# A change to a kernel

A Trainium2 kernel in raw Bass. Each change is traced through the code before it is run; then its result is given, and at the end why.

## The inputs

From the reference program:

~~~python
D_MODEL = 1024
BATCH = 1
SEQ = 1024
DEPTH = 2
DEC_BATCH = 8
DEC_SEQ = 4
PAST_LEN = 2048
PAGE_SIZE = 128
N_EVEN = (DEPTH + 1) // 2
N_ODD = DEPTH // 2
H_A = 4
DK_A = D_MODEL // 16
DV_A = D_MODEL // 8
CHUNK_RET = 128
H_B = 4
DH_B = D_MODEL // 16
DV_B = 2 * DH_B
Q_BLOCK = 128
H_C = 4
DK_C = D_MODEL // 8
DV_C = D_MODEL // 4
GATE_RANK = 16
GATE_TAU = 16.0
CHUNK_GLA = 64
D_FF = ((8 * D_MODEL // 3 + 127) // 128) * 128
CONV_W = 3
ROPE_THETA = 10000.0
EPS = 1e-6
AB_WIDTHS = (H_A * DK_A, H_A * DK_A, H_A * DV_A, H_A * DV_A, H_B * 2 * DH_B, H_B * 2 * DH_B, H_B * DV_B)
MIX_AB = H_A * DV_A + H_B * DV_B
C_WIDTHS = (H_C * DK_C, H_C * DK_C, H_C * DV_C, H_C * DV_C, GATE_RANK)
MIX_C = H_C * DV_C
kernel_name = 'hybrid_retention_diffattn_gla_convffn_step'
~~~

The reference program's inputs, by name, type and shape:

~~~text
x_prompt: float32 [1, 1024, 1024]
x_sample: float32 [8, 4, 1024]
cache_k: float32 [1, 160, 128, 4, 128]
cache_v: float32 [1, 160, 128, 4, 128]
state_ret: float32 [1, 8, 4, 64, 128]
state_gla: float32 [1, 8, 4, 128, 256]
state_conv: float32 [2, 8, 2, 5632]
page_table: int32 [8, 16]
c_prompt: float32 [1, 1024]
c_sample: float32 [8, 1024]
w_ada: float32 [2, 1024, 6144]
b_ada: float32 [2, 6144]
g_pre_mix: float32 [2, 1024]
g_post_mix: float32 [2, 1024]
g_pre_ffn: float32 [2, 1024]
g_post_ffn: float32 [2, 1024]
w_in_ab: float32 [1, 1024, 3072]
w_out_ab: float32 [1, 1024, 1024]
lam_q1: float32 [1, 64]
lam_k1: float32 [1, 64]
lam_q2: float32 [1, 64]
lam_k2: float32 [1, 64]
g_diff: float32 [1, 128]
w_in_c: float32 [1, 1024, 3088]
w_gate_c: float32 [1, 16, 512]
b_gate_c: float32 [1, 512]
g_gla: float32 [1, 256]
w_out_c: float32 [1, 1024, 1024]
w_up: float32 [2, 1024, 5632]
conv_w: float32 [2, 3, 5632]
conv_b: float32 [2, 5632]
w_down: float32 [2, 2816, 1024]
~~~

## The kernel

This version passes the check below. Parts that the changes do not touch are left out, as marked.

~~~python
from contextlib import ExitStack
import numpy as np
import concourse.bass as bass
from concourse import mybir
F32 = mybir.dt.float32
F32R = mybir.dt.float32r
I32 = mybir.dt.int32
ALU = mybir.AluOpType
ACT = mybir.ActivationFunctionType
AX = mybir.AxisListType
LN_EXP = "natural_log_exp_and_others"
P = 128
D = 1024
KB = D // P
SEQ = 1024
NB = 8
NS = 4
TS = NB * NS
T = SEQ + TS
# ... lines 20 to 22 left out
CH = 128
NCH = SEQ // CH
TILES = NCH + 1
H = 4
# ... lines 27 to 41 left out
    at, n = {}, 0
# ... lines 43 to 46 left out
        at[name] = (n, n + w)
# ... lines 48 to 57 left out
class Kit:
    def __init__(self, nc, stack, tag, spare=None):
        self.nc, self.stack, self.tag, self.spare, self.used = nc, stack, tag, spare, 0
    def sb(self, name, shape, dt=F32):
        n = int(np.prod(shape[1:]))
        if self.spare is not None and dt != F32R and self.used + n <= self.spare.shape[1]:
            view = self.spare[0:shape[0], self.used:self.used + n]
            self.used += n
            if dt != F32:
                view = view.bitcast(dt)
            names = "abcd"[:len(shape) - 1]
            return view.rearrange(f"p ({' '.join(names)}) -> p {' '.join(names)}",
                                  **dict(zip(names[1:], shape[2:]))) if len(shape) > 2 else view
        return self.stack.enter_context(self.nc.sbuf_tensor(f"{self.tag}_{name}", shape, dt))
# ... lines 72 to 74 left out
    def sem(self, name):
        Kit.taken.append(self.nc.alloc_semaphore(f"{self.tag}_{name}"))
        return Kit.taken[-1]
# ... lines 78 to 84 left out
        self.eng, self.sem, self.n, self.base = eng, sem, 0, 0
# ... lines 86 to 106 left out
        block = stack.enter_context(nc.Block())
        @block.sync
        def _(sp):
            sp.dma_start(g.const[:], consts).then_inc(landed, 16)
            sp.dma_start(g.vec[:], vecs).then_inc(landed, 16)
            for i, v in enumerate(g.lam_in):
                sp.dma_start(lam_rows[:, i, :], v.to_broadcast([P, 64])).then_inc(landed, 16)
        @block.vector
        def _(dve):
            nc.vector.memset(g.ones[:], 1.0)
            nc.vector.memset(g.eps[:], EPS)
            dve.wait_ge(landed, 96)
            chain = Seq(dve, ch)
            for i in range(2):
                chain.link(nc.vector.tensor_tensor(prod[:, i, :], lam_rows[:, 2 * i, :], lam_rows[:, 2 * i + 1, :],
                                                   ALU.mult))
            chain.link(nc.vector.tensor_reduce(out=dots[:], in_=prod[:], axis=AX.X, op=ALU.add))
            gd = g.vcol("g_diff")
            chain.link(nc.vector.tensor_scalar(gd, gd, 1.0 - LAM_INIT, None, ALU.mult))
            dve.wait_ge(ex, 1)
            chain.link(nc.vector.tensor_tensor(g.lam[:, 0:1], exps[:, 0:1], exps[:, 1:2], ALU.subtract))
            chain.link(nc.vector.tensor_scalar(g.lam[:, 1:2], g.lam[:, 0:1], LAM_INIT, -1.0, ALU.add, ALU.mult))
        @block.scalar
        def _(act):
            act.wait_ge(ch, 3)
            nc.scalar.activation(exps[:], dots[:], ACT.Exp).then_inc(ex, 1)
# ... lines 133 to 190 left out
def stage_modulation(nc, g, w_ada, cT_dram, n_units):
    with ExitStack() as stack:
        k = Kit(nc, stack, "ada")
        cT = k.sb("cT", [P, KB, C9])
        c_in, zeroed, silu, dv = k.sem("c_in"), k.sem("zeroed"), k.sem("silu"), k.sem("dv")
        ada = Modulation(nc, g, k, w_ada, 0)
        block = stack.enter_context(nc.Block())
        @block.sync
        def _(sp):
            sp.dma_start(cT[:], cT_dram).then_inc(c_in, 16)
            for n in range(n_units):
                if n >= 2:
                    sp.wait_ge(ada.multiplied, n - 1)
                ada.load(sp, n, n % 2)
        @block.scalar
        def _(act):
            ada.start_scalar(act)
            act.wait_ge(c_in, 16)
            act.wait_ge(zeroed, 1)
            nc.scalar.activation(g.silu_c[:, :, 0:C9], cT[:], ACT.Silu).then_inc(silu, 1)
            for n in range(n_units):
                ada.take(act, n)
        @block.tensor
        def _(pe):
            ada.start_tensor(pe)
            pe.wait_ge(silu, 1)
            for n in range(n_units + 1):
                if n < n_units:
                    ada.multiply(pe, n, n % 2, 16 * (n // 2 + 1))
                if n:
                    ada.turn(pe, n - 1)
        @block.vector
        def _(dve):
            nc.vector.memset(g.silu_c[:], 0.0).then_inc(zeroed, 1)
            ada.start_vector(dve)
            for n in range(n_units):
                ada.add(dve, n)
            dve.wait_ge(ada.added, n_units + 1)
            ada.finish(Seq(dve, dv), 0, range(n_units * BA // KB))
# ... lines 230 to 247 left out
        block = stack.enter_context(nc.Block())
# ... lines 249 to 258 left out
        at = {}
# ... lines 260 to 309 left out
        def _(sp):
            for n in range(NP):
                sp.dma_start(x[n][:], x_in[:, :, n * W:(n + 1) * W]).then_inc(x_landed[n], 16)
            if y is not None:
                for n in range(NP):
                    sp.wait_ge(dv, at[("x", n)])
                    sp.dma_start(x_out[:, :, n * W:(n + 1) * W], x[n][:]).then_inc(x_stored, 16)
                sp.wait_ge(x_stored, 16 * NP)
# ... lines 318 to 357 left out
        def _(pe):
            for j in range(len(jobs)):
                pe.wait_ge(squared, j + 1)
                if j >= NSL:
                    pe.wait_ge(logged, j - NSL + 1)
                for b in range(KB):
                    last = nc.tensor.matmul(ss[j % NSL][:, 0:W], g.ones[:], sq[j % NSL][:, b, :],
                                            start=(b == 0), stop=(b == KB - 1))
                last.then_inc(summed, 1)
        if pre is not None:
            @block.gpsimd
            def _(pool):
                for n in range(NP):
                    pool.wait_ge(scaled, n + 1)
                    nc.gpsimd.tensor_tensor(piece(g.ahi, n), hf[n % NSL][:], bc(g.ones[:, 0:1, None], [P, KB, W]),
                                            ALU.mult).then_inc(hid, 1)
# ... lines 374 to 411 left out
        block = stack.enter_context(nc.Block())
        @block.sync
        def _(sp):
            for u in range(2):
                sp.dma_start(st[u][:], w[u]).then_inc(landed[u], 16)
            with sp.Fori(1, n_units // 2) as i:
                for u in range(2):
                    sp.wait_ge(made, i * 2 + (u - 1))
                    sp.dma_start(st[u][:], w[i * 2 + u]).then_inc(landed[u], 16)
        @block.gpsimd
        def _(pool):
            split_units(nc, pool, g, n_units // 2, st, hi, lo, landed, made, used,
                        lambda i, u: i * 2 + (u + 1), pc)
        @block.tensor
        def _(pe):
            pe.sem_inc(used, 2)
            with pe.Fori(0, n_units // 2) as i:
                for u in range(2):
                    pe.wait_ge(made, i * 2 + (u + 1))
                    pe.wait_ge(taken, i * 2 + (u + 1))
                    for n in range(NT):
                        last = three_passes(nc, acc[u][:, n, 0:TT],
                                            lambda kk: hi[u][:, kk * P:(kk + 1) * P],
                                            lambda kk: lo[u][:, kk * P:(kk + 1) * P],
                                            lambda kk: third(g.ahi, n)[:, kk, :],
                                            lambda kk: third(g.alo, n)[:, kk, :], KB)
                    last.then_inc(used, 1)
        @block.vector
        def _(dve):
            split_first(nc, None, dve, st, hi, lo, landed, made, pc)
# ... lines 442 to 459 left out
class State:
    def __init__(self, nc, stack):
        def sb(name, shape, dt=F32):
            return stack.enter_context(nc.sbuf_tensor(name, shape, dt))
# ... lines 464 to 469 left out
    def col(self, name):
        return cols(self.const, name)
# ... lines 472 to 480 left out
def stage_project(nc, g, tag, spare, w, rotated, plain, dst, w_ada=None, ada_first=0):
    (n_rot, rot_out), (n_plain, plain_out) = rotated, plain
    passes = n_rot + n_plain
    with ExitStack() as stack:
# ... lines 485 to 505 left out
        block = stack.enter_context(nc.Block())
# ... lines 507 to 509 left out
        def _(sp):
            for u in range(2):
                sp.dma_start(st[u][:], w[u]).then_inc(landed[u], 16)
            with sp.Fori(1, passes) as i:
                for u in range(2):
                    sp.wait_ge(made, i * 2 + (u - 1))
                    sp.dma_start(st[u][:], w[i * 2 + u]).then_inc(landed[u], 16)
        @block.gpsimd
        def _(pool):
            split_units(nc, pool, g, passes, st, hi, lo, landed, made, summed,
                        lambda i, u: i * DEPTH + (u + 1) * TILES, pc)
# ... lines 521 to 600 left out
        def _(act):
# ... lines 602 to 609 left out
            def finish(i, rotate):
# ... lines 611 to 613 left out
                for q in range(DEPTH):
# ... lines 615 to 621 left out
                    if not rotate:
                        act.wait_ge(summed, i * DEPTH + (q + 1 + DEPTH))
                        act.wait_ge(stored[q % NR], (i * (DEPTH // NR) + (q // NR + 1)) * 16)
                        nc.scalar.activation(res[q % NR][0:r], acc[q % NR][0:r, 0:GW], ACT.Copy).then_inc(ready, 1)
# ... lines 626 to 629 left out
                    if rotate:
                        act.wait_ge(turned, i * DEPTH + (q + 1 + NR))
                        nc.scalar.activation(dst[:, bass.ds(i * 4 + 2 * u, 2), t * P:t * P + r],
                                             turn[q % 2][:, :, 0:r], ACT.Copy).then_inc(copied, 1)
# ... lines 634 to 649 left out
def stage_tail(nc, g, tag, l, gated, weights, gate, w_out, w, y, x_in, x_mid, x_out, conv_in, conv_out, room,
# ... lines 651 to 663 left out
    with ExitStack() as stack:
# ... lines 665 to 690 left out
        bank = k.ps("acc", [P, 8, 512])
# ... lines 692 to 702 left out
        tap, prod, lod, zeroed = k.sem("tap"), k.sem("prod"), k.sem("lo"), k.sem("zeroed")
# ... lines 704 to 711 left out
        block = stack.enter_context(nc.Block())
        def S(u):
# ... lines 714 to 795 left out
        def _(pool):
            pool.wait_ge(m.t_made, 2 * NT)
            for n in range(NT):
                pool.wait_ge(m.x_stored[n], 16)
            nc.gpsimd.memset(y[:], 0.0).then_inc(zeroed, 1)
        @block.tensor
        def _(pe):
# ... lines 803 to 876 left out
            thirds(S(0), 0, (1,)).then_inc(first_done, 1)
# ... lines 878 to 885 left out
            thirds(S(0), 0, (2,)).then_inc(used, 1)
            thirds(S(1), 1, (2,)).then_inc(used, 1)
            pe.wait_ge(up_taken, 1)
            thirds(S(2), 0, (2,)).then_inc(used, 1)
# ... lines 890 to 973 left out
        def _(act):
            nc.scalar.preload_act_table_set(LN_EXP)
            def round_unit(u, i=0):
                act.wait_ge(landed[u % 2], i * 48 + 16 * (u // 2 + 1))
                act.wait_ge(used, i * 6 + (u + 1))
                nc.scalar.activation(hi[u % NSL][:], st[u % 2][:], ACT.Copy).then_inc(rounded, 1)
# ... lines 980 to 993 left out
            def head_hi(j):
                act.wait_ge(h_mixed, j + 1)
                nc.scalar.activation(pair(g.ahi, j), pair(y, j), ACT.Copy).then_inc(h_hi, 1)
# ... lines 997 to 1112 left out
            nc.scalar.activation(up[0][:, 2:2 + T01].rearrange("p (n t) -> p n t", n=2), acc[0][:, 0:2, 0:TT],
                                 ACT.Copy).then_inc(first_taken, 1)
# ... lines 1115 to 1117 left out
            def hidden(n, j, first, used_a, used_b, down_used, rounds, odd, i=0):
                for x in range(2):
# ... lines 1120 to 1129 left out
                    nc.scalar.activation(samples(up[x])[:, None, :, 0:2], cin[:, bass.ds(c, 1), :, :],
                                         ACT.Copy).then_inc(up_taken, 1)
# ... lines 1132 to 1148 left out
                nc.scalar.activation(ghi[j][:, SEQ:T].rearrange("p (b t) -> p b t", t=NS),
                                     samples(cv[0])[:, :, 2:], ACT.Copy).then_inc(hid, 1)
# ... lines 1151 to 1193 left out
            def next_first(q):
# ... lines 1195 to 1197 left out
                nc.scalar.activation(third(y, n)[:, u, :], bank[:, q % 6, 0:TT], ACT.Copy).then_inc(n_taken, 1)
# ... lines 1199 to 1231 left out
        def _(dve):
# ... lines 1233 to 1445 left out
            dve.wait_ge(zeroed, 1)
            with dve.Fori(1, PAIRS - 1) as i:
# ... lines 1448 to 1473 left out
QA, QB, KA, KBK = 0, 2, 6, 8
# ... lines 1475 to 1477 left out
def load_pages(sp, ids, q, cache):
    return [sp.value_load(ids[0:1, bass.ds(q * NPG + j, 1)], min_val=0, max_val=cache.shape[0] - 1) for j in range(NPG)]
def load_page(sp, cache, page, order, dst, j):
    return sp.dma_start(dst[:, j:j + 1], cache[bass.ds(page, 1)].rearrange(order))
def stage_retention(nc, g, qkT, rot, val, o, state_in, state_out, sstate_out, pages, ids, cache_k, kt):
    with ExitStack() as stack:
        k = Kit(nc, stack, "ret")
# ... lines 1485 to 1492 stand in the diff
        ps_s = [k.ps(f"ps_s{z}", [P, H, CH]) for z in range(2)]
# ... lines 1494 to 1500 stand in the diff
        def v_src(at, n):
            return val[VA_GROUP:VA_GROUP + 2, at, :].rearrange("g p f -> p g f")
        @block.sync
        def _(sp):
            def load(z, at):
                sp.dma_start(v[z][:].rearrange("p (g h) e -> p g (h e)", g=2), v_src(at, CH)).then_inc(v_in[z], 16)
                sp.dma_start(kn[z][:], rot[KA_GROUP, at, :]).then_inc(v_in[z], 16)
            for z in range(2):
                load(z, slice(z * CH, (z + 1) * CH))
            with sp.Fori(1, NCH // 2) as i:
                for z in range(2):
                    sp.wait_ge(deltaed, i * 2 + (z + 1))
                    load(z, bass.ds(i * 2 * CH + z * CH, CH))
            sp.wait_ge(stated, NCH + 1)
            sp.dma_start(state_out, S[:]).then_inc(state_stored, 16)
            sp.wait_ge(state_stored, 16)
        @block.scalar
        def _(act):
            act.sem_inc(copied, 2)
            with act.Fori(0, NCH // 2) as i:
                for z in range(2):
# ... lines 1522 to 1527 stand in the diff
                                         ACT.Copy).then_inc(copied, 1)
        @block.tensor
        def _(pe):
# ... lines 1531 to 1540 stand in the diff
                for z in range(2):
                    score(i, z)
                for z in range(2):
                    pe.wait_ge(v_in[z], i * 32 + 32)
                    pe.wait_ge(masked, i * 2 + (z + 1))
                    pe.wait_ge(stated, i * 2 + (z + 1))
# ... lines 1547 to 1553 stand in the diff
                        last = nc.tensor.matmul(ps_d[64 * (h % 2):64 * (h % 2) + 64, 0, (h // 2) * DV:(h // 2 + 1) * DV],
                                                ks[z][:, h * 64:(h + 1) * 64], v[z][:, h, :], start=True, stop=True)
# ... lines 1556 to 1563 stand in the diff
            with dve.Fori(0, NCH // 2) as i:
                for z in range(2):
# ... lines 1566 to 1576 stand in the diff
                                            bc(g.col("deck")[:, :, None], [P, H, 64]), ALU.mult)
                    dve.wait_ge(scored, i * 2 + (z + 3))
                    nc.vector.tensor_tensor(sm[z][:], ps_s[z][:], g.col("decay").rearrange("p (h i) -> p h i", h=H),
                                            ALU.mult).then_inc(masked, 1)
                for z in range(2):
                    dve.wait_ge(deltaed, i * 2 + (z + 3))
                    for b in range(2):
                        last = nc.vector.scalar_tensor_tensor(
                            out=S[:, b, :], in0=S[:, b, :], scalar=g.col("decc")[:, b:b + 1],
                            in1=ps_d[:, 0, b * DV:(b + 1) * DV], op0=ALU.mult, op1=ALU.add)
                    last.then_inc(stated, 1)
    with ExitStack() as stack:
# ... lines 1589 to 1591 left out
        zeroed = k.sem("zeroed")
        kn = k.sb("kn", [TS, 256])
        ks = k.sb("ks", [P, 256])
        qz = k.sb("qz", [P, H, TS])
        qd = k.sb("qd", [P, H, TS])
        sm = k.sb("sm", [TS, H, TS])
        ss = k.sb("ss", [P, NB, 2, DV])
        ps_s = k.ps("ps_s", [TS, H, TS])
        ps_o = k.ps("ps_o", [P, H, TS])
        ps_d = k.ps("ps_d", [P, 2, NB, DV])
        landed, out_done, ids_in, keys_in = (k.sem(x) for x in ("landed", "out_done", "ids_in", "keys_in"))
        qready, scored, masked, summed, deltaed, stated, dv = (
            k.sem(x) for x in ("qready", "scored", "masked", "summed", "deltaed", "stated", "dv"))
        block = stack.enter_context(nc.Block())
        @block.sync
        def _(sp):
            sp.dma_start(v[:].rearrange("p (g h) e -> p g (h e)", g=2),
                         val[VA_GROUP:VA_GROUP + 2, SEQ:T, :].rearrange("g p f -> p g f")).then_inc(landed, 16)
            sp.dma_start(kn[:], rot[KA_GROUP, SEQ:T, :]).then_inc(landed, 16)
            sp.dma_start(ss[:], state_in).then_inc(landed, 16)
            sp.dma_start(ids[:], pages.rearrange("b p -> (b p)")[None, :]).then_inc(ids_in, 16)
            sp.wait_ge(ids_in, 16)
            for j, page in enumerate(load_pages(sp, ids, 0, cache_k)):
                load_page(sp, cache_k, page, "o p h k -> p o h k", kt[j // GP], j % GP).then_inc(keys_in, 16)
            sp.wait_ge(stated, 1)
            sp.dma_start(sstate_out, ss[:]).then_inc(out_done, 16)
            sp.wait_ge(out_done, 16)
            sp.wait_ge(keys_in, 16 * NPG)
        @block.gpsimd
        def _(pool):
            for x in (ks, vm):
                nc.gpsimd.memset(x[:], 0.0).then_inc(zeroed, 1)
        @block.tensor
        def _(pe):
            pe.wait_ge(qready, 1)
            for h in range(H):
                last = nc.tensor.matmul(ps_s[:, h, :], qkT[:, KA + h // 2, SEQ:T], qz[:, h, :], start=True, stop=True)
            last.then_inc(scored, 1)
            pe.wait_ge(landed, 48)
            pe.wait_ge(masked, 1)
# ... lines 1632 to 1644 left out
        def _(dve):
# ... lines 1646 to 1649 left out
            last.then_inc(qready, 1)
            dve.wait_ge(qready, 1)
            nc.vector.tensor_tensor(qd[:], qz[:], g.col("sdecq").rearrange("p (h i) -> p h i", h=H), ALU.mult)
            dve.wait_ge(landed, 48)
            dve.wait_ge(zeroed, 2)
            nc.vector.tensor_tensor(ks[0:TS].rearrange("p (h d) -> p h d", h=H), kn[:].rearrange("p (h d) -> p h d", h=H),
                                    bc(g.col("sdeck")[0:TS, :, None], [TS, H, 64]), ALU.mult)
            for b in range(NB):
                nc.vector.tensor_scalar(vm[0:TS, :, b, :], v[:], g.col("bmask")[0:TS, b:b + 1], None, ALU.mult)
            dve.wait_ge(scored, 1)
            nc.vector.tensor_tensor(sm[:], ps_s[:], g.col("sdecay")[0:TS].rearrange("p (h i) -> p h i", h=H),
                                    ALU.mult).then_inc(masked, 1)
            dve.wait_ge(deltaed, 1)
            for b in range(2):
                last = nc.vector.scalar_tensor_tensor(out=ss[:, :, b, :], in0=ss[:, :, b, :],
                                                      scalar=g.col("sdecc")[:, b:b + 1], in1=ps_d[:, b, :, :],
# ... lines 1666 to 1668 left out
        def _(act):
            act.wait_ge(summed, 1)
            nc.scalar.activation(o[:, 0:H, SEQ:T], ps_o[:], ACT.Copy)
# ... lines 1672 to 1674 left out
        block = stack.enter_context(nc.Block())
        @block.sync
        def _(sp):
            for dst, src in pairs:
                sp.dma_start(dst, src).then_inc(stored, 16)
            sp.wait_ge(stored, 16 * len(pairs))
def stage_attention(nc, g, qkT, cache_k, cache_v, ids, kt, val, o):
    SC = 64 ** -0.5
    STEPS = 2 * NCH
    G = PG
    ROWS = 2 * H * NS
    SPP = NB * NCH // (H * NCH)
    SEQS = 2 * SPP
    WIN = STEPS // SEQS
    BT = 4
# ... lines 1690 to 1696 stand in the diff
        mx, nm, sums, rs = (k.sb(x, [P, 2]) for x in ("mx", "nm", "sums", "rs"))
        ps_s = k.ps("ps_s", [P, 2, SEQ])
# ... lines 1699 to 1705 stand in the diff
        vn = k.sb("vn", [NS, H * DV])
        cqz = k.sb("cqz", [P, H * (ROWS + 2 * NS)])
        ckn = k.sb("ckn", [P, H, NS])
        cp = k.sb("cp", [P, GP * PAGE])
        cpn = k.sb("cpn", [P, NS])
# ... lines 1711 to 1722 left out
        c_zeroed, c_qready, c_scored, c_maxed, c_exped, c_sums, c_turned, c_pready = (
            k.sem(f"c_{x}") for x in ("zeroed", "qready", "scored", "maxed", "exped", "sums", "turned", "pready"))
        c_diff, c_rexp, c_weighted, c_summed, c_wcol, c_scaled, c_picked, c_copied, c_dv = (
            k.sem(f"c_{x}") for x in ("diff", "rexp", "weighted", "summed", "wcol", "scaled", "picked", "copied", "dv"))
        block = stack.enter_context(nc.Block())
        W_COL, PICK = slice(0, 1), 16
        NEW_T, M_ROW, S_ROW, NEW = slice(0, P), slice(P, 2 * P), slice(2 * P, 3 * P), slice(3 * P, 3 * P + NS)
        def batches(s):
            return s % NCH // BT + 1
        PASS_BT = sum(batches(s) for s in range(STEPS))
        def batch_at(s):
            return sum(batches(x) for x in range(s))
        def new_cols(i, r):
            return bass.ds(i * (SEQS * NS) + (SEQ + r * NS), NS)
        @block.sync
        def _(sp):
# ... lines 1739 to 1741 left out
            def values(q, page):
                sp.wait_ge(c_summed, q + 1)
                sp.dma_start(vn[:].rearrange("t (g f) -> t g f", g=2), val[VB_GROUP:VB_GROUP + 2,
                             bass.ds(q * NS + SEQ, NS), :].rearrange("g t f -> t g f")).then_inc(vn_in, 16)
# ... lines 1746 to 1748 left out
                sp.sem_inc(k_in[n], 16 * GP)
            values(0, load_pages(sp, ids, 0, cache_v))
            with sp.Fori(1, NB) as q:
                page = load_pages(sp, ids, q, cache_k)
                sp.wait_ge(c_scored, q + 1)
# ... lines 1754 to 1774 stand in the diff
            pe.sem_inc(turned, PASS_BT)
            pe.sem_inc(summed, STEPS)
            pe.sem_inc(c_scored, 1)
# ... lines 1778 to 1792 stand in the diff
                pe.wait_ge(aready, i * PASS_BT + (batch_at(s) + c + 1))
                for j in range(c * BT, min(c * BT + BT, s % NCH + 1)):
                    last = nc.tensor.transpose(ps_t[:, j % BT, :], p[s % 3][:, j * CH:(j + 1) * CH], g.ident())
                last.then_inc(turned, 1)
            def product(i, s):
                u, qb = divmod(s, NCH)
                if qb == 0:
                    pe.wait_ge(v_in[u], i * 16 + 16)
                pe.wait_ge(aready, i * PASS_BT + (batch_at(s + 1) + 1))
                pe.wait_ge(copied, i * STEPS + (s + 1))
                for j in range(qb + 1):
                    last = nc.tensor.matmul(ps_o[:, 0:CH], v[u][:, j, :], aT[s % 2][:, j, :],
                                            start=(j == 0), stop=(j == qb))
# ... lines 1806 to 1841 left out
                nc.tensor.matmul(bank_b[n * ROWS:(n + 1) * ROWS, :], cpnT[:, n * ROWS:(n + 1) * ROWS], vn[:],
                                 start=False, stop=True).then_inc(c_summed, 1)
            def cached_picks(i, r):
                pe.wait_ge(c_scaled, i * SEQS + (r + 2))
                for h in range(H):
# ... lines 1847 to 1853 stand in the diff
                    if 2 <= s < STEPS + 2:
                        for c in range(batches(s - 2)):
                            turn(i, s - 2, c)
                    if s < STEPS:
                        (cached_scores, cached_turns, cached_products, cached_picks)[s % WIN](i, s // WIN)
# ... lines 1859 to 1861 left out
        def _(dve):
            start = Seq(dve, c_zeroed)
            start.link(nc.vector.memset(cqz[:], 0.0))
            maps = g.col("maps")[0:1]
# ... lines 1866 to 1868 left out
            def masked_max(i, s):
                qb = s % NCH
                L = (qb + 1) * CH
                for m in range(2):
                    link = i * (LINKS * STEPS) + (LINKS * s + 2 * m)
                    diag = ps_s[:, m, qb * CH:L]
                    dve.wait_ge(scored, i * (2 * STEPS) + (2 * s + m + 5))
                    nc.vector.tensor_tensor(diag, diag, g.col("causal"), ALU.add).then_inc(dv, 1)
                    dve.wait_ge(dv, link + 1)
                    nc.vector.tensor_reduce(out=mx[:, m:m + 1], in_=ps_s[:, m, 0:L], axis=AX.X, op=ALU.max)\
                        .then_inc(dv, 1)
                    dve.wait_ge(dv, link + 2)
                    dve.wait_ge(exped, i * (2 * STEPS) + (2 * s + m + 1))
                    nc.vector.tensor_scalar(nm[:, m:m + 1], mx[:, m:m + 1], -SC, None, ALU.mult).then_inc(maxed, 1)
            def mix(i, s):
                L = (s % NCH + 1) * CH
                link = i * (LINKS * STEPS) + (LINKS * s + 4)
                dve.wait_ge(exped, i * (2 * STEPS) + (2 * s + 4))
# ... lines 1887 to 1889 left out
                mine = p[s % 3][:, 0:L]
                nc.vector.tensor_scalar(mine, mine, rs[:, 0:1], None, ALU.mult).then_inc(dv, 1)
                dve.wait_ge(dv, link + 3)
                nc.vector.scalar_tensor_tensor(out=mine, in0=p2[:, 0:L], scalar=rs[:, 1:2], in1=mine, op0=ALU.mult, op1=ALU.add).then_inc(mixed, 1)
# ... lines 1894 to 1960 left out
        def _(act):
            act.sem_inc(exped, 2)
# ... lines 1963 to 1966 left out
            def exps(i, s):
                L = (s % NCH + 1) * CH
# ... lines 1969 to 1973 left out
                if s:
                    act.wait_ge(mixed, i * STEPS + s)
                for m in range(2):
                    act.wait_ge(maxed, i * (2 * STEPS) + (2 * s + m + 1))
                    nc.scalar.activation((p[s % 3], p2)[m][:, 0:L], ps_s[:, m, 0:L], ACT.Exp, scale=SC,
                                         bias=nm[:, m:m + 1], accum_out=sums[:, m:m + 1]).then_inc(exped, 1)
            def take_turned(i, s, c):
                act.wait_ge(turned, i * PASS_BT + (PASS_BT + batch_at(s) + c + 1))
                if c == 0:
                    act.wait_ge(summed, i * STEPS + (s + 1 + STEPS - 2))
                n = min(BT, s % NCH + 1 - c * BT)
                nc.scalar.activation(aT[s % 2][:, c * BT:c * BT + n, :], ps_t[:, 0:n, :], ACT.Copy).then_inc(aready, 1)
            def take_product(i, s):
                u, qb = divmod(s, NCH)
                act.wait_ge(summed, i * STEPS + (s + 1 + STEPS))
                nc.scalar.activation(o[:, bass.ds(i * 2 + (H + u), 1), qb * CH:(qb + 1) * CH], ps_o[:, None, 0:CH],
                                     ACT.Copy).then_inc(copied, 1)
# ... lines 1991 to 1995 left out
            def cached_take(i, r):
                act.wait_ge(c_turned, i * SEQS + (r + 2))
                nc.scalar.activation(cpT[:].rearrange("p j r -> p (j r)"), bank_a[:], ACT.Copy)
                nc.scalar.activation(cpnT[:], bank_b[0:NS, NEW_T], ACT.Copy).then_inc(c_pready, 1)
                act.wait_ge(c_diff, i * SEQS + (r + 1))
                nc.scalar.activation(erow[:], erow[:], ACT.Exp, scale=SC).then_inc(c_rexp, 1)
            def cached_scale(i, r):
                act.wait_ge(c_wcol, i * SEQS + (r + 2))
                act.wait_ge(c_summed, i * SEQS + (r + 2))
                nc.scalar.activation(os_[:], bank_b[:], ACT.Copy, scale=cw[:]).then_inc(c_scaled, 1)
            with act.Fori(0, H // 2) as i:
                for u in range(2):
                    act.wait_ge(summed, i * STEPS + (u + 1) * NCH)
# ... lines 2009 to 2024 left out
def stage_gate(nc, g, w_a, w_gate, scan_mask, b):
    RANK = 16
    with ExitStack() as stack:
# ... lines 2028 to 2032 left out
        zeroed, w_in = k.sem("zeroed"), k.sem("w_in")
# ... lines 2034 to 2041 left out
        block = stack.enter_context(nc.Block())
        @block.sync
        def _(sp):
            sp.dma_start(w[:], w_a).then_inc(w_in, 16)
            sp.dma_start(mask[:], scan_mask).then_inc(landed, 16)
            sp.wait_ge(zeroed, 1)
            sp.dma_start(wg[0:RANK, :], w_gate).then_inc(landed, 16)
        @block.gpsimd
        def _(pool):
            nc.gpsimd.memset(wg[:], 0.0).then_inc(zeroed, 1)
            nc.gpsimd.memset(aT[:], 0.0).then_inc(zeroed, 1)
# ... lines 2053 to 2070 left out
        def _(act):
            nc.scalar.preload_act_table_set(LN_EXP)
            act.wait_ge(summed, 1)
            act.wait_ge(zeroed, 2)
            nc.scalar.activation(by_thirds(aT[0:RANK, None, :]), acc[:, :, 0:TT], ACT.Copy).then_inc(taken, 1)
# ... lines 2076 to 2110 left out
def stage_gla(nc, g, qk, b, levels, v_dram, o, state_out, ahead):
    NL = len(LEVELS)
    IT = 1.0 / TAU
    DG = 256
    with ExitStack() as stack:
# ... lines 2116 to 2120 left out
        ek, eq, kd, qe, kc, kdT, attT, attF = (
# ... lines 2122 to 2125 left out
        S = k.sb("S", [P, H, DG])
        gram = [k.ps(f"gram{z}", [P, H, CH]) for z in range(2)]
        ps_t = k.ps("ps_t", [P, H, CH])
        ps_o = k.ps("ps_o", [P, 2 * H, CH])
        ps_d = k.ps("ps_d", [P, H, DG])
        v_in, lv_in, zeroed, out_done = k.sem("v_in"), k.sem("lv_in"), k.sem("zeroed"), k.sem("out_done")
        subbed, level_exped, k_exped, q_exped, l_exped, scaled, grammed, selected, kcopied, fixed = (
# ... lines 2133 to 2136 left out
        block = stack.enter_context(nc.Block())
# ... lines 2138 to 2143 left out
        def _(sp):
            sp.dma_start(lv[:], levels).then_inc(lv_in, 16)
            for dst, src in ahead:
                sp.dma_start(dst, src).then_inc(ahead_in, 16)
            with sp.Fori(0, NCH) as i:
                sp.wait_ge(deltaed, i + 1)
                sp.dma_start(v[:], v_dram[:, bass.ds(i * CH, CH), :].rearrange("h p e -> p h e")).then_inc(v_in, 16)
            sp.wait_ge(ahead_in, 16 * len(ahead))
            sp.wait_ge(stated, NCH + 1)
            sp.dma_start(state_out, S[:]).then_inc(out_done, 16)
            sp.wait_ge(out_done, 16)
        @block.gpsimd
        def _(pool):
            with pool.Fori(0, NCH) as i:
                bt = chunk(b, i)
                for l, s in enumerate(LEVELS):
                    n = CH // (2 * s)
                    bh, eh = halves(bt, s), halves(E[l][:], s)
                    ref = bc(bh[:, :, :, 0, s - 1:s], [P, H, n, s])
                    pool.wait_ge(scaled, i * NL + (l + 1))
                    pool.sem_inc(opened, 1)
                    nc.gpsimd.tensor_tensor(eh[:, :, :, 0, :], ref, bh[:, :, :, 0, :], ALU.subtract)
                    nc.gpsimd.tensor_tensor(eh[:, :, :, 1, :], bh[:, :, :, 1, :], ref, ALU.subtract).then_inc(subbed, 1)
                pool.wait_ge(kd_made, i + 1)
                pool.sem_inc(opened, 1)
                nc.gpsimd.tensor_tensor(ek[:], bc(bt[:, :, CH - 1:CH], [P, H, CH]), bt, ALU.subtract).then_inc(subbed, 1)
        @block.scalar
        def _(act):
# ... lines 2172 to 2186 left out
            def keys(c):
                act.wait_ge(grammed, c * NG + NG)
                nc.scalar.activation(kc[:], chunk(qk, c)[:, H:2 * H], ACT.Copy).then_inc(kcopied, 1)
            def fix_scores(c):
                act.wait_ge(selected, c * NG + (NG + 2))
                act.wait_ge(summed, c + 1)
                nc.scalar.activation(attF[:], attT[:], ACT.Copy).then_inc(fixed, 1)
            def take(c):
                act.wait_ge(turned, c + 2)
                act.wait_ge(deltaed, c + 1)
                nc.scalar.activation(kdT[:], ps_t[:], ACT.Copy).then_inc(kd_taken, 1)
                act.wait_ge(summed, c + 2)
                nc.scalar.activation(chunk(o, c), ps_o[:], ACT.Copy).then_inc(copied, 1)
# ... lines 2200 to 2216 left out
        def _(pe):
# ... lines 2218 to 2221 left out
            def scores(c, l):
# ... lines 2223 to 2225 left out
                else:
                    pe.wait_ge(kcopied, c + 1)
# ... lines 2228 to 2276 left out
        def _(dve):
            nc.vector.memset(S[:], 0.0)
            nc.vector.memset(attT[:], 0.0).then_inc(zeroed, 1)
            dve.wait_ge(zeroed, 1)
# ... lines 2281 to 2302 left out
            def select(c, l):
# ... lines 2304 to 2308 left out
                nc.vector.copy_predicated(attT[:], bc(lv[:, l, None, :], [P, H, CH]), gram[l % 2][:]).then_inc(selected, 1)
# ... lines 2310 to 2334 left out
def stage_gla_samples(nc, g, qk, b, levels, picks, v, ss, o, state_out):
    IT = 1.0 / TAU
    DG = 256
    LV = [l for l, s in enumerate(LEVELS) if 2 * s <= NS]
    with ExitStack() as stack:
# ... lines 2340 to 2343 left out
        zeroed = k.sem("zeroed")
# ... lines 2345 to 2354 left out
        ps_o = k.ps("ps_o", [P, 2 * H, TS])
        ps_d = k.ps("ps_d", [P, NB, DG])
        landed, dv, exped, grammed, turned, taken, summed, deltaed, done, decayed, out_done = (
            k.sem(x) for x in ("landed", "dv", "exped", "grammed", "turned", "taken", "summed", "deltaed", "done",
                               "decayed", "out_done"))
        block = stack.enter_context(nc.Block())
        at = {}
# ... lines 2362 to 2367 left out
        def _(sp):
            sp.dma_start(lv[:], levels).then_inc(landed, 16)
            sp.dma_start(pick[:], picks).then_inc(landed, 16)
            for h in range(H):
                sp.wait_ge(done, h + 1)
                sp.dma_start(state_out[:, :, h, :], ss[:, :, h, :]).then_inc(out_done, 16)
            sp.wait_ge(out_done, 16 * H)
# ... lines 2375 to 2382 left out
        def _(dve):
# ... lines 2384 to 2397 left out
            dve.wait_ge(exped, 1)
# ... lines 2399 to 2412 left out
            for h in range(H):
                if h < 2:
                    dve.wait_ge(zeroed, h + 2)
# ... lines 2416 to 2424 left out
        def _(pool):
            for x in (kdT, *vm):
                nc.gpsimd.memset(x[:], 0.0).then_inc(zeroed, 1)
        @block.scalar
        def _(act):
# ... lines 2430 to 2433 left out
            nc.scalar.activation(eq[:], bt, ACT.Exp, scale=IT).then_inc(exped, 1)
            act.wait_ge(turned, 1)
            act.wait_ge(zeroed, 1)
            nc.scalar.activation(kdT[0:TS], ps_t[:], ACT.Copy).then_inc(taken, 1)
            for h in range(H):
                act.wait_ge(state_read, h + 1)
                nc.scalar.activation(read[:, h], ps_d[:, 2 * h:2 * h + 2, :], ACT.Copy).then_inc(read_taken, 1)
# ... lines 2441 to 2478 left out
def decoder_step(nc, a, outs):
# ... lines 2480 to 2485 left out
    with ExitStack() as life:
        g = State(nc, life)
        g.lam_in = [a[n] for n in ("lam_q1", "lam_k1", "lam_q2", "lam_k2")]
        def sb(stack, name, shape, dt=F32):
            return stack.enter_context(nc.sbuf_tensor(name, shape, dt))
# ... lines 2491 to 2503 left out
        with ExitStack() as first:
            with ExitStack() as projections:
# ... lines 2506 to 2508 left out
                qkT = sb(first, "qkT", [P, 12, T])
# ... lines 2510 to 2569 left out
    same = (s[:, None] // NS == s[None, :] // NS)
# ... lines 2571 to 2575 left out
    row = np.arange(P)
# ... lines 2577 to 2586 left out
    block, token = np.divmod(np.arange(P)[:, None], TS)
# ... lines 2588 to 2614 left out
def lay_out(i):
# ... lines 2616 to 2631 left out
    qa, ka, va, ga, qb, kb, vb = np.split(w, [256, 512, 1024, 1536, 2048, 2560], axis=1)
# ... lines 2633 to 2680 left out
~~~

## The check

Each version is built for the chip and then run in the instruction-level simulator with its race detector on. The run must end, and the outputs must be finite and agree with the reference within bounds. A version can fail by a data race, a semaphore race, a deadlock, NaN or inf, wrong values, a read of memory that it has not written, or a refusal by the build. The simulator fills memory that was never written with NaN and refuses most reads of bytes that still belong to an earlier tile. The race detector takes semaphore waits and drains, with what follows from them, as order. Queue order serves between TensorE's matmuls and transposes, except in the row-tile case below; on another engine it does not order a compute instruction's write after an earlier compute instruction's read, whatever the distance. It also counts as data races, when nothing orders them, two engines on one PSUM bank and 32-partition quadrant, reads included; two matmuls from different row tiles of one tiling mode into one bank and quadrant; and two Pool instructions in which different Q7 cores both read or both write the same 16 partitions, the cores being counted from each operand's start partition. A wait on an engine's compute instruction covers its earlier compute instructions. Most reads of SBUF or PSUM bytes last written under another tensor's name are refused, padding included.

## Change 1, to the kernel above

~~~diff
--- before.py
+++ after.py
@@ -1485,8 +1485,8 @@
         v = [k.sb(f"v{z}", [P, H, DV]) for z in range(2)]
         kn = [k.sb(f"kn{z}", [P, 256]) for z in range(2)]
         kc = [k.sb(f"kc{z}", [P, 2, CH]) for z in range(2)]
-        qz = [k.sb(f"qz{z}", [P, H, CH]) for z in range(2)]
-        qd = [k.sb(f"qd{z}", [P, H, CH]) for z in range(2)]
+        qd = [k.sb(f"qd{z}", [P, 2, CH]) for z in range(2)]
+        qc = [k.sb(f"qc{z}", [P, 2, CH]) for z in range(2)]
         ks = [k.sb(f"ks{z}", [P, 256]) for z in range(2)]
         sm = [k.sb(f"sm{z}", [P, H, CH]) for z in range(2)]
         S = k.sb("S", [P, 2, DV])
@@ -1494,7 +1494,7 @@
         ps_o = [k.ps(f"ps_o{z}", [P, H, CH]) for z in range(2)]
         ps_d = k.ps("ps_d", [P, 2, 4 * DV])
         v_in = [k.sem(f"v_in{z}") for z in range(2)]
-        zeroed, kcopied, qready, scored, masked = (k.sem(x) for x in ("zeroed", "kcopied", "qready", "scored", "masked"))
+        zeroed, kcopied, scored, masked = (k.sem(x) for x in ("zeroed", "kcopied", "scored", "masked"))
         summed, deltaed, stated, copied = (k.sem(x) for x in ("summed", "deltaed", "stated", "copied"))
         state_stored = k.sem("state_stored")
         block = stack.enter_context(nc.Block())
@@ -1522,6 +1522,8 @@
                     act.wait_ge(scored, i * 2 + (z + 1))
                     nc.scalar.activation(kc[z][:], qkT[:, KA:KA + 2, bass.ds(i * 2 * CH + z * CH, CH)],
                                          ACT.Copy).then_inc(kcopied, 1)
+                    nc.scalar.activation(qc[z][:], qkT[:, QA:QA + 2, bass.ds(i * 2 * CH + z * CH, CH)],
+                                         ACT.Copy).then_inc(kcopied, 1)
                 for z in range(2):
                     act.wait_ge(summed, i * 2 + (z + 1))
                     nc.scalar.activation(o[:, 0:H, bass.ds(i * 2 * CH + z * CH, CH)], ps_o[z][:],
@@ -1531,10 +1533,10 @@
             pe.sem_inc(scored, 2)
             pe.sem_inc(deltaed, 2)
             def score(i, z):
-                pe.wait_ge(kcopied, i * 2 + (z + 1))
-                pe.wait_ge(qready, i * 2 + (z + 1))
+                pe.wait_ge(kcopied, i * 4 + (2 * z + 2))
                 for h in range(H):
-                    last = nc.tensor.matmul(ps_s[z][:, h, :], kc[z][:, h // 2, :], qz[z][:, h, :],
+                    half_ = slice(64 * (h % 2), 64 * (h % 2) + 64)
+                    last = nc.tensor.matmul(ps_s[z][:, h, :], kc[z][half_, h // 2, :], qc[z][half_, h // 2, :],
                                             start=True, stop=True)
                 last.then_inc(scored, 1)
             with pe.Fori(0, NCH // 2) as i:
@@ -1547,7 +1549,8 @@
                     pe.wait_ge(copied, i * 2 + (z + 1))
                     for h in range(H):
                         nc.tensor.matmul(ps_o[z][:, h, :], v[z][:, h, :], sm[z][:, h, :], start=True, stop=False)
-                        last = nc.tensor.matmul(ps_o[z][:, h, :], S[:, h // 2, :], qd[z][:, h, :],
+                        half_ = slice(64 * (h % 2), 64 * (h % 2) + 64)
+                        last = nc.tensor.matmul(ps_o[z][:, h, :], S[half_, h // 2, :], qd[z][half_, h // 2, :],
                                                 start=False, stop=True)
                     last.then_inc(summed, 1)
                     for h in range(H):
@@ -1556,8 +1559,6 @@
                     last.then_inc(deltaed, 1)
         @block.vector
         def _(dve):
-            for z in range(2):
-                nc.vector.memset(qz[z][:], 0.0)
             nc.vector.memset(S[:], 0.0).then_inc(zeroed, 1)
             dve.wait_ge(zeroed, 1)
             dve.sem_inc(stated, 1)
@@ -1566,11 +1567,9 @@
                     at = bass.ds(i * 2 * CH + z * CH, CH)
                     dve.wait_ge(deltaed, i * 2 + (z + 1))
                     for s in range(2):
-                        last = nc.vector.tensor_copy(qz[z][64 * s:64 * s + 64, s::2, :],
-                                                     qkT[64 * s:64 * s + 64, QA:QA + 2, at])
-                    last.then_inc(qready, 1)
-                    dve.wait_ge(qready, i * 2 + (z + 1))
-                    nc.vector.tensor_tensor(qd[z][:], qz[z][:], g.col("decq").rearrange("p (h i) -> p h i", h=H), ALU.mult)
+                        nc.vector.tensor_tensor(
+                            qd[z][64 * s:64 * s + 64], qkT[64 * s:64 * s + 64, QA:QA + 2, at],
+                            g.col("decq")[64 * s:64 * s + 64].rearrange("p (h i) -> p h i", h=H)[:, s::2, :], ALU.mult)
                     dve.wait_ge(v_in[z], i * 32 + 32)
                     nc.vector.tensor_tensor(ks[z][:].rearrange("p (h d) -> p h d", h=H),
                                             kn[z][:].rearrange("p (h d) -> p h d", h=H),
@@ -1690,7 +1689,6 @@
     with ExitStack() as stack:
         k = Kit(nc, stack, "att")
         v = [k.sb(f"v{u}", [P, NCH, DV]) for u in range(2)]
-        qz = [k.sb(f"qz{z}", [P, 2, CH]) for z in range(2)]
         p = [k.sb(f"p{z}", [P, SEQ]) for z in range(3)]
         p2 = k.sb("second", [P, SEQ])
         aT = [k.sb(f"aT{z}", [P, NCH, CH]) for z in range(2)]
@@ -1699,7 +1697,7 @@
         ps_t = k.ps("ps_t", [P, BT, CH])
         ps_o = k.ps("ps_o", [P, 512])
         v_in = [k.sem(f"v_in{u}") for u in range(2)]
-        zeroed, qready, scored, maxed, exped = (k.sem(x) for x in ("zeroed", "qready", "scored", "maxed", "exped"))
+        scored, maxed, exped = (k.sem(x) for x in ("scored", "maxed", "exped"))
         mixed, turned, aready, summed, copied, dv = (
             k.sem(x) for x in ("mixed", "turned", "aready", "summed", "copied", "dv"))
         vt = [k.sb(f"vt{n}", [P, GP, H * DV]) for n in range(G)]
@@ -1754,21 +1752,6 @@
                 for n in range(G):
                     load(n, cache_k, page, "o p h k -> p o h k", kt[n], k_in[n])
                 values(q, page)
-        @block.gpsimd
-        def _(pool):
-            for z in range(2):
-                last = nc.gpsimd.memset(qz[z][:], 0.0)
-            last.then_inc(zeroed, 1)
-            pool.wait_ge(zeroed, 1)
-            with pool.Fori(0, H // 2) as i:
-                for s in range(STEPS):
-                    u, qb = divmod(s, NCH)
-                    pool.wait_ge(scored, i * (2 * STEPS) + (2 * s + 2))
-                    for m in range(2):
-                        last = nc.gpsimd.tensor_copy(
-                            qz[s % 2][64 * m:64 * m + 64, m:m + 1, :],
-                            qkT[64 * m:64 * m + 64, bass.ds(i * 2 + (QB + u), 1), qb * CH:(qb + 1) * CH])
-                    last.then_inc(qready, 1)
         @block.tensor
         def _(pe):
             pe.sem_inc(scored, 4)
@@ -1778,15 +1761,18 @@
             pe.sem_inc(c_summed, 1)
             def score(i, s):
                 u, qb = divmod(s, NCH)
-                pe.wait_ge(qready, i * STEPS + (s + 1))
-                for m in range(2):
-                    pe.wait_ge(exped, i * (2 * STEPS) + (2 * s + m + 1))
-                    for a in range(0, (qb + 1) * CH, 512):
-                        b = min(a + 512, (qb + 1) * CH)
-                        last = nc.tensor.matmul(ps_s[:, m, a:b], qz[s % 2][:, m, :],
-                                                qkT[:, bass.ds(i * 2 + (KBK + u), 1), a:b].rearrange("p o k -> p (o k)"),
+                L = (qb + 1) * CH
+                for a in range(0, L, 512):
+                    b = min(a + 512, L)
+                    for m in range(2):
+                        if a == 0:
+                            pe.wait_ge(exped, i * (2 * STEPS) + (2 * s + m + 1))
+                        half_ = slice(64 * m, 64 * m + 64)
+                        last = nc.tensor.matmul(ps_s[:, m, a:b], qkT[half_, i * 2 + QB + u, qb * CH:L],
+                                                qkT[half_, i * 2 + KBK + u, a:b],
                                                 start=True, stop=True)
-                    last.then_inc(scored, 1)
+                        if b == L:
+                            last.then_inc(scored, 1)
             def turn(i, s, c):
                 if c == 0:
                     pe.wait_ge(mixed, i * STEPS + (s + 1))
@@ -1847,7 +1833,7 @@
                     last = nc.tensor.matmul(bank_a[:, PICK + h * NS:PICK + (h + 1) * NS], os_[:, h * DV:(h + 1) * DV],
                                             g.col("sel")[:, h * NS:(h + 1) * NS], start=True, stop=True)
                 last.then_inc(c_picked, 1)
-            with pe.Fori(0, H // 2) as i:
+            for i in range(H // 2):
                 for s in range(STEPS + 3):
                     if s < STEPS:
                         score(i, s)
~~~

### Trace

1. The diff, in order.
 - Retention buffers: `qz` [P,4,128] ×2 goes; `qd` shrinks to [P,2,128] ×2; `qc` [P,2,128] ×2 arrives.
 - Retention semaphores: `qready` goes.
 - Retention scalar: a second copy per unit, `qkT[:, QA:QA+2, …]` to `qc[z]`, also increments `kcopied`.
 - Retention tensor: `score` waits for `kcopied` at `i*4 + (2*z+2)` and contracts 64 partitions, `kc[z][half_]` with `qc[z][half_]`, into `ps_s[z][:, h, :]`.
 - Retention tensor, output: the second matmul contracts `S[half_]` with `qd[z][half_]` into `ps_o[z]`.
 - Retention vector: the `qz` memsets and copies go; `qd` is made by two 64-partition multiplies.
 - Attention: `qz`, `zeroed`, `qready` and the Pool block go; `score` reads 64-partition halves of `qkT` directly into `ps_s[:, m, a:b]`, with the chunk loop outside the `m` loop.
 - Attention tensor loop: `Fori` becomes a Python `range(H // 2)`.

2. Names and space. `qc` is written under its own name by the scalar copy before any read. Retention drops 4 KiB per partition of `qz`, drops 2 KiB from `qd` and adds 2 KiB of `qc`, so the total falls. In the vector block `last` is still bound before `last.then_inc(stated, 1)` by the `S` update. The retention block's printed lines no longer use `qready`.

3. Do the new `kcopied` counts match? Per unit n = 2i + z the scalar queue adds 2. For i=0 z=0 the wait is 2, for z=1 it is 4. For i=1 z=0 it is 6, and units 0, 1 and 2 give 6. For i=3 z=1 it is 16, and eight units give 16. All increments come from one engine, and the value is reached only after both copies of the unit. This holds.

4. May the scalar engine overwrite `qc[z]` while it is being read? It first runs `act.wait_ge(scored, i * 2 + (z + 1))`. With `pe.sem_inc(scored, 2)`, unit n waits for n+1, so n-1 scores have ended, unit n-2 among them. That is the previous reader of the same slot. The added copy follows that wait, so it is ordered.

5. May the vector engine overwrite `qd[z]` early? `dve.wait_ge(deltaed, i * 2 + (z + 1))` with the preset of 2 means that n-1 units have passed their delta matmuls, n-2 included, and the reads of `qd` precede those matmuls on the tensor queue. In the other direction, the tensor engine reads `qd` after `pe.wait_ge(masked, …)`. The `masked` increment sits on a later vector instruction, and a wait on it covers the earlier multiplies. No gap here.

6. Is the `qd` operand right? `decq` viewed as [64, 4, 128] and sliced `s::2` gives [64, 2, 128], heads s and s+2. Head h sits at rows 64·(h%2), column h//2, so column b of half s is head 2b+s. The values match. Both SBUF inputs start in the same quadrant, 0 or 64.

7. Which PE tile does each `score` matmul use? For h=0, `half_` is 0:64; for h=1, 64:128; for h=2, 0:64; for h=3, 64:128. K is 64 and M is 128, so the instructions alternate between row tile 0 and row tile 64 of a single tiling mode. Before, every matmul read `kc[z][:, h // 2, :]` over all 128 rows.

8. Where do they write? `ps_s[z]` is [P, 4, 128] in fp32: 4·128·4 = 2048 bytes per partition, exactly one bank. Head 0 writes bytes 0 to 511, head 1 bytes 512 to 1023, and both cover partitions 0 to 127, so all four quadrants of the same bank.

9. Does anything order head 0 before head 1? The loop is `for h in range(H)` with no wait inside, and only the last matmul carries `then_inc(scored, 1)`. Queue order serves between TensorE's matmuls and transposes except across row tiles of one tiling mode that write one bank and quadrant. The Trainium skill's PSUM page says that different row tiles may not access one bank at the same time, and that software must keep them apart; two such writes in one bank and quadrant raise the collision or silently give wrong sums. Its TensorE page says that matmuls on distinct row groups run concurrently, starting about 4 ns apart. Disjoint columns do not help, since the bank is the unit. The pair h=0, h=1 of unit 0 is thus already a race on the first trip, and it recurs at h=1/h=2 and h=2/h=3, and for z=1.

10. Does the same hold for `ps_o[z]`? Between `S[half 0]` of h=0 and `S[half 64]` of h=1 stands the full-row matmul `v[z][:, h, :]` for h=1, which occupies all row groups. The two 64-row tiles are not adjacent, and 128-row against 64-row is not one tiling mode. This place is not needed for the finding.

11. `ps_s[z]` reuse without `qready`. `score` of unit n overwrites what `masked` of unit n-2 read. The tensor engine waited for `masked` at (i-1)·2+z+1 in the previous trip before coming round, which covers it.

12. Attention `score`. `ps_s` is [P, 2, 1024] fp32, so m=0 takes two banks and m=1 the next two. Rows 0:64 write only the first pair and rows 64:128 only the second. For qb=7 the order is a=0 m=0, a=0 m=1, a=512 m=0, a=512 m=1: neighbouring row tiles never share a bank. The `scored` increment falls on the final chunk of each m, twice per step, as `2 * s + m + 5` expects.

13. Could the attention reorder deadlock? The m=1 wait now comes before m=0's last chunk. It asks for exp (s-1, 1), which depends on earlier steps, among them `maxed` of s-1 and `mixed` of s-2. There is no circle. The removed Pool waits guarded only `qz`; `qkT` is not written by any printed attention line.

14. Python loop. With integer i, `i * 2 + QB + u` runs over 2 to 5 and `i * 2 + KBK + u` over 8 to 11, inside the 12 columns. The waits take plain numbers, matching what the other engines' `Fori` counts give. Some cached helpers are left out and are not judged.

15. Weighing. Operands start at 0 or 64 with equal partitions, so no refusal by the build is visible. Counts, slots and values hold elsewhere. The decisive fault is in retention's `score`, on its first unit: adjacent matmuls from row tiles 0 and 64 of one mode into the one bank of `ps_s[0]`, unordered on every schedule. The forecast is that the race detector reports a PSUM data race there, before attention is reached.

Verdict before the run: it fails with a data race (chance of passing: 4 in 100).

### Result

The version failed with a data race.

~~~text
PsumBankConflict: PSUM bank conflict (core 0): PE WRITE(ret_ps_s0) and the earlier PE WRITE(ret_ps_s0) both use PSUM bank 0, partitions 0-31, and nothing orders them: the earlier instruction is PE instruction #3085 and engine PE is only synchronized with PE instructions through #3084. PSUM collision: two Tensor Engine matmuls from different row tiles (stationary operands at SBUF partitions 0 and 64, tiling mode 64x128) write the same PSUM bank quadrant (partitions 0-127 and 0-127) without ordering. The PE array runs different row tiles of one tiling mode concurrently; on trn2 this is NRT error 1004 (PSUM_COLLISION) at 4 or more fp32 columns per matmul and silently wrong sums at 1-2 columns.
Prior Instruction I-3711 :  PE Matmult wait:S[ret_kcopied]>=R[PE_tmp_3708] out=[dt.float32@ret_ps_s0_set:[[512, 128], [1, 128]]] in=[dt.float32@ret_qc0_set:[[256, 64], [1, 128]], dt.float32@ret_kc0_set:[[256, 64], [1, 128]]] start_tensor_calc=True stop_tensor_calc=True tile_size=(64, 128) tile_position=(0, 0) 
Current Instruction I-3712 :  PE Matmult out=[dt.float32@ret_ps_s0_set+128:[[512, 128], [1, 128]]] in=[dt.float32@ret_qc0_set+16384:[[256, 64], [1, 128]], dt.float32@ret_kc0_set+16384:[[256, 64], [1, 128]]] start_tensor_calc=True stop_tensor_calc=True tile_size=(64, 128) tile_position=(64, 0) 
~~~

## Trying a fix

Steps 7 to 9 found this fault. PE #3085 (I-3712, head 1, row tile 64) and I-3711 (head 0, row tile 0) both write `ret_ps_s0`, bank 0, in mode 64x128. PE is synchronized only through #3084. The repair orders the two row halves. The alternation in `ps_o[z]` gets the same order.

~~~diff
--- before.py
+++ after.py
@@ -1496,4 +1496,5 @@
         v_in = [k.sem(f"v_in{z}") for z in range(2)]
         zeroed, kcopied, scored, masked = (k.sem(x) for x in ("zeroed", "kcopied", "scored", "masked"))
+        halved = k.sem("halved")
         summed, deltaed, stated, copied = (k.sem(x) for x in ("summed", "deltaed", "stated", "copied"))
         state_stored = k.sem("state_stored")
@@ -1535,8 +1536,12 @@
             def score(i, z):
                 pe.wait_ge(kcopied, i * 4 + (2 * z + 2))
-                for h in range(H):
+                for h in (0, 2, 1, 3):
+                    if h == 1:
+                        pe.wait_ge(halved, i * 4 + (z + 1))
                     half_ = slice(64 * (h % 2), 64 * (h % 2) + 64)
                     last = nc.tensor.matmul(ps_s[z][:, h, :], kc[z][half_, h // 2, :], qc[z][half_, h // 2, :],
                                             start=True, stop=True)
+                    if h == 2:
+                        last.then_inc(halved, 1)
                 last.then_inc(scored, 1)
             with pe.Fori(0, NCH // 2) as i:
@@ -1548,9 +1553,13 @@
                     pe.wait_ge(stated, i * 2 + (z + 1))
                     pe.wait_ge(copied, i * 2 + (z + 1))
-                    for h in range(H):
+                    for h in (0, 2, 1, 3):
+                        if h == 1:
+                            pe.wait_ge(halved, i * 4 + (z + 3))
                         nc.tensor.matmul(ps_o[z][:, h, :], v[z][:, h, :], sm[z][:, h, :], start=True, stop=False)
                         half_ = slice(64 * (h % 2), 64 * (h % 2) + 64)
                         last = nc.tensor.matmul(ps_o[z][:, h, :], S[half_, h // 2, :], qd[z][half_, h // 2, :],
                                                 start=False, stop=True)
+                        if h == 2:
+                            last.then_inc(halved, 1)
                     last.then_inc(summed, 1)
                     for h in range(H):
~~~

Heads 0 and 2 share row tile 0, and heads 1 and 3 share row tile 64; the wait on head 2 separates the pairs. Each trip adds four to `halved`: scores wait for 4i+1 and 4i+2, outputs for 4i+3 and 4i+4. Bank reuse follows waits for `masked` or `copied`. Buffers do not grow. The main risk is a fault in attention that the first one hid, perhaps in a left-out helper. Chance of passing: 82 in 100.

The patched version passed the check.

The run confirms that the wait between heads 0, 2 and heads 1, 3 cures the reported race; the patched version was not run on a chip. It keeps the 64-row operands and gives up the overlap of the two row halves. No run shows whether the `ps_o[z]` wait is needed. "PE #3085 (I-3712" is false: the message gives #3085 to the earlier instruction, I-3711, head 0.

## Why change 1 failed

The deciding rule is in the check's text, the message and the Trainium skill's PSUM page: TensorE queue order does not serve where two row tiles of one mode write one bank and quadrant, and they may not do so together. Before the change all 128 rows were contracted, with the other head's rows of `qz` at zero. A chip would be harmed too: the skill records error 1004 as measured at four or more fp32 columns.

The trace in hindsight. Steps 7 to 9 decided it. One statement is too broad. Step 13: "The m=1 wait now comes before m=0's last chunk" holds only where L exceeds 512, that is for qb 4 to 7; for qb 0 to 3 there is one chunk and the wait follows it. The conclusion stands.

Step 10, on `ps_o`, rested on an inference about mixed modes. The patched version puts a wait between the two row halves there as well, so no run tests that inference. The `kcopied` counts and the halved `qd` of steps 3 to 6, and the attention changes of steps 12 to 14, remain in the patched version, which passed this check.

To carry over. When a change drops zero padding and slices matmul operands by partition halves, check for each pair of matmuls from different row tiles of one tiling mode, neighbours or not, whether their outputs share a PSUM bank and quadrant, and if so whether a wait orders them. Here attention gave each half its own banks, while retention packed all heads into one.
